# A change to a kernel

A Trainium2 kernel in raw Bass for eight cores. Each change is traced through the code before it is run; then its result is given, and at the end why.

## The inputs

From the reference program:

~~~python
D_MODEL = 1024
BATCH = 2
SEQ = 8192
DEPTH = 2
N_MIXERS = 2
CONV_WIDTH = 31
POOL_WINDOWS = (2, 4, 8, 16)
N_POOL_GROUPS = len(POOL_WINDOWS)
POOL_GROUP_DIM = D_MODEL // N_POOL_GROUPS
D_FF = ((8 * D_MODEL // 3 + 255) // 256) * 256
N_ADA = 6
EPS = 1e-6
N_CONV_LAYERS = (DEPTH + 1) // 2
N_POOL_LAYERS = DEPTH // 2
def setup_inputs(seed: int = 0) -> dict:
    key = jax.random.key(seed)
    ks = iter(jax.random.split(key, 32))
    D, F = D_MODEL, D_FF
    nrm = lambda shape, s: jax.random.normal(next(ks), shape, jnp.float32) * s
    return {
        "x": nrm((BATCH, SEQ, D), 1.0),
        "c": nrm((BATCH, D), 1.0),
        "ada_w": nrm((DEPTH, D, N_ADA * D), 0.5 * D ** -0.5),
        "ada_b": nrm((DEPTH, N_ADA * D), 0.01),
        "norm_mix_g": 1.0 + nrm((DEPTH, D), 0.02),
        "norm_ffn_g": 1.0 + nrm((DEPTH, D), 0.02),
        "conv_w1": nrm((N_CONV_LAYERS, D, 2 * D), D ** -0.5),
        "conv_b1": nrm((N_CONV_LAYERS, 2 * D), 0.01),
        "conv_wdw": nrm((N_CONV_LAYERS, CONV_WIDTH, D), CONV_WIDTH ** -0.5),
        "conv_bdw": nrm((N_CONV_LAYERS, D), 0.01),
        "conv_ln_g": 1.0 + nrm((N_CONV_LAYERS, D), 0.02),
        "conv_ln_b": nrm((N_CONV_LAYERS, D), 0.01),
        "conv_w2": nrm((N_CONV_LAYERS, D, D), D ** -0.5),
        "conv_b2": nrm((N_CONV_LAYERS, D), 0.01),
        "pool_w": nrm((N_POOL_LAYERS, N_POOL_GROUPS, POOL_GROUP_DIM, POOL_GROUP_DIM), POOL_GROUP_DIM ** -0.5),
        "pool_ls": 1.0 + nrm((N_POOL_LAYERS, D), 0.02),
        "ffn_w_gate": nrm((DEPTH, D, F), D ** -0.5),
        "ffn_w_up": nrm((DEPTH, D, F), D ** -0.5),
        "ffn_w_down": nrm((DEPTH, F, D), F ** -0.5),
        "final_g": 1.0 + nrm((D,), 0.02),
    }
~~~

## The kernel

This version passes the check below. Parts that the changes do not touch are left out, as marked.

~~~python
import numpy as np
import contextlib
import concourse.bass as bass
import concourse.mybir as mybir
from concourse.bass_utils import run_bass_kernel_spmd
F32 = mybir.dt.float32
BF16 = mybir.dt.bfloat16
U8 = mybir.dt.uint8
AF = mybir.ActivationFunctionType
ALU = mybir.AluOpType
DSIZE = {F32: 4, BF16: 2, U8: 1}
D = 1024
NCH = 8
FF = 2816
NFC = 22
KW = 31
TOK = 2048
PH = 8
HB = 6
NB = HB + TOK // PH
NT = NB * PH
TB0 = [0, 54, 106, 158, 210]
TNB = [54, 52, 52, 52, 52]
NTL = len(TB0)
TILES = list(range(NTL))
SKIP = {"a1": 0, "a3": 4, "f0": 4, "pm": 4, "f1": 6, "fin": 6}
NG = 8
NM = 5
TAP = NG * NM
PIECES = [(0, 4), (4, 4), (8, 4), (12, 4), (16, 3), (19, 3)]
NP = len(PIECES)
NF = 4
NMAX = PH * max(TNB)
EPS = 1e-6
ADA_BLK = 512
N_ADA_BLK = 6 * D // ADA_BLK
POOL_W = (2, 4, 8, 16)
QB = [12, 13, 13, 13, 13]
BANDC = PH * (13 + 3 * 12 + 3 * 2)
PV = {}
# ... lines 41 to 45 left out
NPV = _o
class Ev:
    def __init__(self, sem, keys, step=1):
        self.sem = sem
        self.at = {k: step * (i + 1) for i, k in enumerate(keys)}
def blocks(k, j):
    lo = SKIP[k] if j == 0 else 0
    return TB0[j] + lo, TNB[j] - lo
def ncols(k, j):
    return PH * blocks(k, j)[1]
def spread(groups, steps):
    out, s = [], 0
    for g in range(groups):
        k = -(-(steps - s) // (groups - g))
        out.append(list(range(s, s + k)))
        s += k
    return out
PE_LEN = {"mods": 5, "bw": 5, "st": 8, "pw1": 16, "conv": 3, "pw2": 8, "g": 8, "u": 8, "dn": 4, "q": 3, "mix": 5}
CHAIN_LEN = {"st": 0, "rt": 32, "rc": 8, "sc": 5, "ln": 7, "q": 9, "mix": 8, "sq": 3, "xb": 3, "y": 4, "mods": 6}
def weave(base, *tracks):
    out = []
    for n, (t, lo, hi) in enumerate([(base, 0, 1)] + list(tracks)):
        w = [(PE_LEN if n == 0 else CHAIN_LEN).get(s[0], 0) for s in t]
        total, at = max(1, sum(w)), 0
        for s, v in zip(t, w):
            out.append((lo + (hi - lo) * (at + (v / 2 if n == 0 else 0)) / total, n, s))
            at += v
    return [s for _, _, s in sorted(out, key=lambda v: v[:2])]
def sq(k, j):
    return [("sq", k, j, c) for c in range(NCH)]
def norm(k, j):
    return [("st", k, j), ("rt", k, j), ("rc", k, j)] + [("sc", k, j, c) for c in range(NCH)]
def lnorm(j):
    return [("st", "a3", j), ("rt", "a3", j), ("rc", "a3", j)] + [("ln", j, c) for c in range(NCH)]
def with_squares(steps, k, j):
    out = []
    for c, s in enumerate(steps):
        out += [s] + ([("sq", k, j, c - 1)] if c else [])
    return out + [("sq", k, j, NCH - 1)]
def ffn_unit(unit, before, k=None):
    dn = [("dn",) + before + (do,) for do in range(NCH)] if before else []
    dn = with_squares(dn, k, before[2]) if k else dn
    if not unit:
        return dn
    out = []
    for fi, share in enumerate(spread(PIECES[unit[1]][1], len(dn))):
        out += [("g",) + unit + (fi,), ("u",) + unit + (fi,)] + [dn[i] for i in share]
    return out
def first_order():
    out = sq("a1", 0) + [("st", "a1", 0), ("rt", "a1", 0), ("rc", "a1", 0), ("mods", 2), ("mods", 3), ("der", 0, "mix")]
    out += [("sc", "a1", 0, c) for c in range(NCH)]
    for j in TILES:
        steps = [("pw1", oc, j) for oc in range(4)]
        for oc in range(4 if j == 0 else 0):
            steps.insert(2 * oc + 1, ("mask", oc))
        if j == 0:
            nxt = sq("a1", 1) + norm("a1", 1)
            steps = [("mods", 0), ("mods", 1), ("der", 0, "sh"), ("bw", 0)] + steps[:4] + [("bw", 1)] + steps[4:]
            out += steps[:8] + nxt[:9] + steps[8:11] + nxt[9:11] + steps[11:] + nxt[11:]
        elif j + 1 < NTL:
            nxt = sq("a1", j + 1) + norm("a1", j + 1)
            out += nxt[:8] + steps[:1] + nxt[8:11] + steps[1:2] + nxt[11:14] + steps[2:3] + nxt[14:17] + steps[3:] + nxt[17:]
        else:
            out += steps
    base = [(oc, j) for oc in range(4, NCH) for j in TILES]
    after = {i: [] for i in range(len(base))}
    for c, at in enumerate(((1, 2), (3, 4), (5, 6), (8, 9), (10, 11), (13, 14), (18, 19))):
        for g in range(NG):
            after[at[g // 4]].append(("conv", c, g))
    for c, at in ((2, 3), (3, 5), (4, 7), (5, 10), (6, 12), (7, 15)):
        for q in range(4):
            after[at + q // 2].append(("cm", c, q))
    for i in range(4, 9):
        after[1 + 4 * (i - 4)] += [("mods", i), ("ada", i + 1)]
    after[5].append(("der", 0, "gm"))
    for i, t in enumerate([("xb", j, c) for j in TILES for c in range(NCH)]):
        after[8 + i // 4].append(t)
    out += [("cm", c, q) for c in range(2) for q in range(4)]
    for i, (oc, j) in enumerate(base):
        out += [("bw", oc // 2)] if j == 0 and oc % 2 == 0 else []
        out += [("pw1", oc, j)] + ([("mask", oc)] if j == 0 else []) + after[i]
    return out + [("conv", NCH - 1, g) for g in range(NG)]
def order():
# ... lines 129 to 151 left out
    before = units[-1]
# ... lines 153 to 168 left out
        steps = ffn_unit(unit, before, k)
# ... lines 170 to 184 left out
        before = unit
# ... lines 186 to 201 left out
def build_nc():
    nc = bass.Bass("TRN2", target_bir_lowering=False)
    x_d = nc.dram_tensor("x", [128, NCH, NT], F32, kind="ExternalInput").ap()
    pv_d = nc.dram_tensor("pv", [128, NPV], F32, kind="ExternalInput").ap()
    adaw_d = nc.dram_tensor("adaw", [2, N_ADA_BLK, 128, NCH * ADA_BLK], F32, kind="ExternalInput").ap()
    w1_d = nc.dram_tensor("w1", [4, 128, NCH * 512], F32, kind="ExternalInput").ap()
    wv_d = nc.dram_tensor("wv", [128, NCH * TAP * PH], F32, kind="ExternalInput").ap()
    w2_d = nc.dram_tensor("w2", [128, NCH * D], F32, kind="ExternalInput").ap()
    wg_d = nc.dram_tensor("wg", [2, 128, NCH * FF], F32, kind="ExternalInput").ap()
    wu_d = nc.dram_tensor("wu", [2, 128, NCH * FF], F32, kind="ExternalInput").ap()
    wd_d = nc.dram_tensor("wd", [2, 128, NFC * D], F32, kind="ExternalInput").ap()
    pw_d = nc.dram_tensor("pw", [128, 4 * 2 * 256], F32, kind="ExternalInput").ap()
    band_d = nc.dram_tensor("band", [128, 4 * BANDC], F32, kind="ExternalInput").ap()
    y_d = nc.dram_tensor("y", [128, NCH, TOK], F32, kind="ExternalOutput").ap()
    with contextlib.ExitStack() as st:
        SB_BYTES = 212480
        sb = st.enter_context(nc.sbuf_tensor("sb", [128, SB_BYTES], U8))
        ps = st.enter_context(nc.psum_tensor("ps", [128, 4096], F32))
        cur = [0]
        def carve(nbytes):
            a = cur[0]
            cur[0] = a + (nbytes + 63) // 64 * 64
            assert cur[0] <= SB_BYTES, ("SBUF overflow", cur[0])
            return a
        def view(off, shape, dt):
            n = int(np.prod(shape)) * DSIZE[dt]
            a = sb[:, off:off + n].bitcast(dt)
            if len(shape) == 2:
                a = a.rearrange("p (a b) -> p a b", a=shape[0])
            elif len(shape) == 3:
                a = a.rearrange("p (a b c) -> p a b c", a=shape[0], b=shape[1])
            return a
        def cols(buf, n):
            return buf[:, :n].rearrange("p (s b) -> p s b", s=PH)
        X = view(carve(NCH * NT * 4), [NCH, NT], F32)
        UV_off = carve(NCH * NT * 2)
        UV = view(UV_off, [NCH, PH, NB], BF16)
        PVS = view(carve(NPV * 4), [NPV], F32)
        MOD = view(carve(2 * 48 * 4), [2, 48], F32)
        DER = view(carve(2 * 6 * 8 * 4), [2, 6, 8], F32)
        CACT = view(carve(8 * 2), [8], BF16)
        CSIL = view(carve(8 * 4), [8], F32)
        SHB = view(carve(8 * 2), [8], BF16)
        B1E = view(carve(16 * 4), [16], F32)
        EQ = view(carve(16 * 2), [16], BF16)
        ONESD = view(carve(128 * 2), [128], BF16)
        EPSB = view(carve(4), [1], F32)
        RS = [view(carve(NMAX * 4), [NMAX], F32) for _ in range(2)]
        TB = [view(carve(NMAX * 4), [NMAX], F32) for _ in range(2)]
        SG = [view(carve(NMAX * 4), [NMAX], F32) for _ in range(2)]
        SLOT = 3 * NCH * NF * 128 * 2
        SQ_BYTES = NCH * 416 * 2
        HA_off = carve(NCH * NT * 2)
        HA = view(HA_off, [NCH, NT], BF16)
        SQF = view(HA_off + SLOT, [NCH, 416], BF16)
        MEAN = view(HA_off + SLOT + SQ_BYTES, [416], F32)
# ... lines 258 to 261 left out
        SQA = view(R_off + NCH * D * 2, [NCH, 416], BF16)
        CM_off = R_off + NCH * D * 2
        CM = [view(CM_off + i * TAP * 256, [TAP, 16, PH], BF16) for i in range(2)]
        UP_off = CM_off + 2 * TAP * 256
        UP = [view(UP_off + i * NG * NB * 2, [NG, NB], BF16) for i in range(3)]
# ... lines 267 to 275 left out
        PW = view(P_off, [4, 2, 256], BF16)
        BAND = view(P_off + 4096, [4, BANDC], BF16)
        Q = [view(P_off + 4096 + 3520 + i * D * 2, [D], BF16) for i in range(5)]
        SQP = view(P_off + 4096 + 3520 + 5 * D * 2, [NCH, 416], BF16)
        assert 4 * BANDC * 2 <= 3520 and 4096 + 3520 + 5 * D * 2 + SQ_BYTES <= SLOT
        ADA_off = carve(NCH * ADA_BLK * 2)
        ADA = view(ADA_off, [NCH, ADA_BLK], BF16)
        ADA4 = [view(o, [NCH, ADA_BLK], BF16) for o in (UV_off + 4 * NT * 2, ADA_off, HA_off, HA_off + NCH * ADA_BLK * 2)]
        HM = view(ADA_off, [NCH, 416], BF16)
        Z_off = carve(2 * NF * 416 * 2)
        Z = [view(Z_off + i * NF * 416 * 2, [NF, 416], BF16) for i in range(2)]
        WV = view(Z_off, [NCH * TAP, PH], BF16)
        PSB = [ps[:, b * 512:(b + 1) * 512] for b in range(8)]
        def pv(name, i=0, n=1):
            return PVS[:, PV[name] + i: PV[name] + i + n]
        def mod_vec(L, v):
            return MOD[:, L, v * 8:(v + 1) * 8]
        def xv(k, j, c):
            t = X[:, c, PH * TB0[j]:PH * (TB0[j] + TNB[j])].rearrange("p (s b) -> p s b", s=PH)
            return t[:, :, TNB[j] - blocks(k, j)[1]:]
        def uv(k, j, c):
            b0, nb = blocks(k, j)
            return UV[:, c, :, b0:b0 + nb]
        ALL = order()
        def of(*kinds):
            return [s for s in ALL if s[0] in kinds]
        PAIR = of("pw1", "g")
        PAIR_I = {s: i for i, s in enumerate(PAIR)}
        OUT = of("conv", "pw2", "dn", "mix")
        OUT_I = {s: i for i, s in enumerate(OUT)}
        ONE = [s for s in ALL if s[0] in ("mods", "bw") or s[:2] == ("st", "a3") or s[0] == "q" and s[3] == 0]
        ONE_I = {s: i for i, s in enumerate(ONE)}
        ZERO = [s for s in ALL if s[0] == "st" or s[0] == "q" and s[3] == 1]
        ZERO_I = {s: i for i, s in enumerate(ZERO)}
        TBS = [s for s in of("sc", "ln") if s[1] != "a1"]
        TBS_I = {s: i for i, s in enumerate(TBS)}
        STS = of("st")
        UNITS = []
# ... lines 314 to 316 left out
        UNIT_I = {u: i for i, u in enumerate(UNITS)}
        RING = [(L, p) for L in (0, 1) for p in range(NP)]
        def sem(name):
            return st.enter_context(nc.semaphore(name))
        d_pv = sem("d_pv")
        d_x = [sem("d_x%d" % j) for j in TILES]
        d_ada4 = [sem("d_ada4_%d" % i) for i in range(4)]
        d_ada = sem("d_ada")
        d_wv = sem("d_wv")
        d_w1 = [sem("d_w1_%d" % i) for i in range(4)]
# ... lines 327 to 349 left out
        dve_const = Ev(sem("dve_const"), range(4))
# ... lines 351 to 364 left out
        def slot_of(L, p):
            return RING.index((L, p)) % 3
        def ring_need(L, p):
            return 16 * (RING.index((L, p)) // 3 + 1)
        def sq_buf(k):
            return {"a1": SQ1, "a3": SQA, "pm": SQP}.get(k, SQF)
        def rs_buf(k):
            return RS[1] if k in ("a3", "pm") else RS[0]
        def last_use(k, j):
            return {"a3": ("ln", j, NCH - 1), "fin": ("y", j, NCH - 1)}.get(k, ("sc", k, j, NCH - 1))
        def b1_col(oc, gate):
            return B1E[:, 4 * (oc // 2) + 2 * gate + oc % 2:][:, :1]
        def pair_banks(s):
            i = PAIR_I[("g",) + s[1:] if s[0] == "u" else s] % 2
            return PSB[2 + 2 * i], PSB[3 + 2 * i]
        def out_bank(s):
            return PSB[6 + OUT_I[s] % 2]
        def part(j, i):
            if i < 0:
                return 0, PH * 2, Q[0]
            return (PH * 2 if j == 0 else 0) + i * PH * QB[j], PH * QB[j], Q[(1 + 4 * j + i) % 5]
        def band_own(j, i, g, lo=0):
            rows = PH * QB[j]
            o = 0 if j else PH * 13 + PH * 12 * (0 if i else 1 + lo)
            return BAND[:rows, g, o:o + rows]
        def band_past(j, i, g):
            o = PH * (13 + 3 * 12) + 16 * (2 if (j, i) == (0, 0) else 1 if j == 0 or (j, i) == (1, 0) else 0)
            return BAND[:part(*past(j, i))[1], g, o:o + 16]
        def past(j, i):
            return (j, i - 1) if i or j == 0 else (j - 1, 3)
        with nc.Block() as block:
            @block.sync
            def _(e):
                def up_load(c):
                    e.wait_ge(dve_u.sem, dve_u.at["pw1", c, NTL - 1])
                    e.wait_ge(dve_mask.sem, dve_mask.at["mask", c])
                    if c == 0:
                        e.wait_ge(pe_stat.sem, pe_stat.at["st", "a1", NTL - 1])
                    if c >= 3:
                        e.wait_ge(d_v[c % 3], 16 * NG * (c // 3))
                    for g in range(NG):
                        e.dma_start(out=UP[c % 3][:, g, :],
                                    in_=UV[16 * g:16 * (g + 1), c].rearrange("p s b -> p (s b)")).then_inc(d_up[c % 3], 16)
                def v_store(c):
                    for g in range(NG):
                        e.wait_ge(act_v.sem, act_v.at["conv", c, g])
                        if g == 0:
                            e.wait_ge(d_up[c % 3], 16 * NG * (c // 3 + 1))
                        e.dma_start(out=UV[16 * g:16 * (g + 1), c, :, 4:NB], in_=UP[c % 3][:, g, 4:NB]).then_inc(d_v[c % 3], 16)
                e.dma_start(out=PVS, in_=pv_d).then_inc(d_pv, 16)
                for j in TILES:
                    if j == 1:
                        e.wait_ge(d_ada4[1], 16)
                    if j in (2, 3):
                        e.wait_ge(d_w1[j - 2], 16)
                    a, b = PH * TB0[j], PH * (TB0[j] + TNB[j])
                    e.dma_start(out=X[:, :, a:b], in_=x_d[:, :, a:b]).then_inc(d_x[j], 16)
                up_load(0)
                for c in range(1, NCH):
                    up_load(c)
                    v_store(c - 1)
                v_store(NCH - 1)
                for j in TILES:
                    b0, nb = blocks("fin", j)
                    a = PH * (b0 - HB)
                    if j in (0, NTL - 1):
                        for c in range(NCH):
# ... lines 432 to 439 left out
            def _(e):
                def ada(i):
                    L, b = divmod(i, N_ADA_BLK)
                    src = adaw_d[L, b].rearrange("p (k c) -> p k c", k=NCH)
                    if i < 4:
                        e.dma_start(out=ADA4[i], in_=src).then_inc(d_ada4[i], 16)
                        return
                    if i == 4:
                        e.wait_ge(pe_mod.sem, pe_mod.at["mods", 1])
                    else:
                        e.wait_ge(pe_mod.sem, pe_mod.at["mods", i - 1])
                    e.dma_start(out=ADA, in_=src).then_inc(d_ada, 16)
                def w1(b):
                    if b == 3:
                        e.wait_ge(pe_pw1.sem, pe_pw1.at["pw1", 3, NTL - 1])
                    e.dma_start(out=W1[b], in_=w1_d[b].rearrange("p (k c) -> p k c", k=NCH)).then_inc(d_w1[b], 16)
                def w2(h):
                    e.wait_ge(pe_pw1.sem, pe_pw1.at["pw1", 7 if h else 1, NTL - 1])
                    if h == 1:
                        e.wait_ge(d_v[(NCH - 1) % 3], 16 * NG * ((NCH - 1) // 3 + 1))
                    a = NCH // 2
                    e.dma_start(out=W2[:, a * h:a * (h + 1), :],
                                in_=w2_d[:, a * h * D:a * (h + 1) * D].rearrange("p (k c) -> p k c", k=a)).then_inc(d_w2[h], 16)
                def weights(L, p):
# ... lines 464 to 467 left out
                    if r == 0:
                        e.wait_ge(pe_pw1.sem, pe_pw1.at["pw1", NCH - 1, NTL - 1])
                    elif r == 1:
                        for c in range(NCH - 3, NCH):
                            e.wait_ge(d_v[c % 3], 16 * NG * (c // 3 + 1))
                        e.wait_ge(pe_out.sem, pe_out.at["conv", NCH - 1, NG - 1])
                    elif r == 2:
                        e.wait_ge(pe_out.sem, pe_out.at["pw2", NTL - 1, NCH - 1])
                        e.wait_ge(pe_stat.sem, pe_stat.at["st", "a3", NTL - 1])
                    elif r == 7:
                        e.wait_ge(pe_out.sem, pe_out.at["mix", NTL - 1, NCH - 1])
                        e.wait_ge(pe_stat.sem, pe_stat.at["st", "pm", NTL - 1])
                    else:
                        e.wait_ge(pe_out.sem, pe_out.at[("dn",) + RING[r - 3] + (NTL - 1, NCH - 1)])
                    off = NCH * 128 * f0
                    e.dma_start(out=g[:, :, :nf * 128],
                                in_=wg_d[L, :, off:off + NCH * nf * 128].rearrange("p (k c) -> p k c", k=NCH)).then_inc(d_rg[0][s], 16)
                    e.dma_start(out=u[:, :, :nf * 128],
                                in_=wu_d[L, :, off:off + NCH * nf * 128].rearrange("p (k c) -> p k c", k=NCH)).then_inc(d_rg[1][s], 16)
                    e.dma_start(out=d[:, :nf, :],
                                in_=wd_d[L, :, f0 * D:(f0 + nf) * D].rearrange("p (f c) -> p f c", f=nf)).then_inc(d_rg[2][s], 16)
                ada(2)
                ada(3)
                e.wait_ge(d_x[0], 16)
                w1(0)
                ada(0)
                ada(1)
                e.wait_ge(d_x[1], 16)
                w1(1)
                e.wait_ge(d_x[NTL - 1], 16)
                e.dma_start(out=WV, in_=wv_d.rearrange("p (a r) -> p a r", r=PH)).then_inc(d_wv, 16)
                w1(2)
                ada(4)
                w1(3)
                w2(0)
                for s in ALL:
                    if s[0] == "ada":
                        ada(s[1])
                    elif s[0] == "w2":
                        w2(s[1])
# ... lines 508 to 514 left out
            def _(e):
                def out_free(s):
                    i = OUT_I[s]
                    if i >= 2:
                        t = OUT[i - 2]
                        if t[0] == "conv":
                            e.wait_ge(act_v.sem, act_v.at[t])
                        else:
                            e.wait_ge(dve_x.sem, dve_x.at[t])
                def pair_free(s):
                    i = PAIR_I[s]
                    if i >= 2:
                        t = PAIR[i - 2]
                        if t[0] == "pw1":
                            e.wait_ge(dve_u.sem, dve_u.at[t])
                        else:
                            e.wait_ge(dve_z.sem, dve_z.at[("u",) + t[1:]])
                def one_free(s):
                    i = ONE_I[s]
                    if i:
                        t = ONE[i - 1]
                        if t[0] == "mods":
                            e.wait_ge(dve_mod.sem, dve_mod.at[t])
                        elif t[0] == "bw":
                            e.wait_ge(dve_b1.sem, dve_b1.at[t])
                        elif t[0] == "q":
                            e.wait_ge(act_q.sem, act_q.at[t])
                        else:
                            e.wait_ge(dve_var.sem, dve_var.at[t[2], 1])
                def zero_free(s):
                    i = ZERO_I[s]
                    if i:
                        t = ZERO[i - 1]
                        if t[0] == "q":
                            e.wait_ge(act_q.sem, act_q.at[t])
                        elif t[1] == "a3":
                            e.wait_ge(act_mean.sem, act_mean.at[t[2]])
                        else:
                            e.wait_ge(act_rt.sem, act_rt.at[("rt",) + t[1:]])
                def mods(s):
                    i = s[1]
                    if i < 4:
                        e.wait_ge(d_ada4[i], 16)
                        w = ADA4[i]
                    else:
                        e.wait_ge(d_ada, 16 * (i - 3))
                        w = ADA
                    one_free(s)
                    for jj in range(4):
                        for kc in range(NCH):
                            m = e.matmul(PSB[1][:, jj:jj + 1], w[:, kc, jj * 128:(jj + 1) * 128],
                                         CACT[:, kc:kc + 1], start=kc == 0, stop=kc == NCH - 1)
                    m.then_inc(pe_mod.sem, 1)
                def shift_bias(s):
                    b = s[1]
                    e.wait_ge(d_w1[b], 16)
                    e.wait_ge(dve_der.sem, dve_der.at[0, "sh"])
                    one_free(s)
                    for jj in range(4):
                        for kc in range(NCH):
                            m = e.matmul(PSB[1][:, jj:jj + 1], W1[b][:, kc, jj * 128:(jj + 1) * 128], SHB[:, kc:kc + 1],
                                         start=kc == 0, stop=kc == NCH - 1)
                    m.then_inc(pe_bw.sem, 1)
                def stat(s):
                    _, k, j = s
                    n = ncols(k, j)
                    if (k, j) == ("a1", 0):
                        e.wait_ge(dve_const.sem, 4)
                    zero_free(s)
                    if k == "a3":
                        one_free(s)
                        for c in range(NCH):
                            e.wait_ge(act_sq.sem, act_sq.at["sq", k, j, c])
                            e.matmul(cols(PSB[0], n), ONESD, uv(k, j, c), start=c == 0, stop=c == NCH - 1)
                    bank = PSB[1] if k == "a3" else PSB[0]
                    for c in range(NCH):
                        e.wait_ge(act_sq.sem, act_sq.at["sq", k, j, c])
                        m = e.matmul(bank[:, :n], ONESD, sq_buf(k)[:, c, :n], start=c == 0, stop=c == NCH - 1)
                    m.then_inc(pe_stat.sem, 1)
                def pw1(s):
                    _, oc, j = s
                    n = ncols("a1", j)
                    a = PH * TB0[j]
                    w = W1[oc // 2]
                    jj = oc % 2
                    if j == 0:
                        e.wait_ge(d_w1[oc // 2], 16)
                    pair_free(s)
                    pa, pg = pair_banks(s)
                    for kc in range(NCH):
                        if oc == 0:
                            e.wait_ge(dve_h.sem, dve_h.at["sc", "a1", j, kc])
                        e.matmul(pa[:, :n], w[:, kc, jj * 128:(jj + 1) * 128], HA[:, kc, a:a + n],
                                 start=kc == 0, stop=kc == NCH - 1)
# ... lines 609 to 612 left out
                def conv(s):
                    _, c, g = s
                    if g == 0:
                        e.wait_ge(d_up[c % 3], 16 * NG * (c // 3 + 1))
                        e.wait_ge(dve_cm.sem, dve_cm.at["cm", c, 3])
                    out_free(s)
                    n = NB - 4
                    for m_ in range(NM):
                        m = e.matmul(out_bank(s)[:, :n], CM[c % 2][:, g * NM + m_].rearrange("p a r -> p (a r)"),
                                     UP[c % 3][:, g, 4 - m_:NB - m_], start=m_ == 0, stop=m_ == NM - 1)
                    m.then_inc(pe_out.sem, 1)
# ... lines 624 to 636 left out
                def gate(s):
                    _, L, p, j, fi = s
                    k = "f%d" % L
                    n = ncols(k, j)
                    pair_free(s)
                    if j == 0 and fi == 0:
                        e.wait_ge(d_rg[0][slot_of(L, p)], ring_need(L, p))
                    for kc in range(NCH):
                        if p == 0 and fi == 0:
                            e.wait_ge(act_tb.sem, act_tb.at["sc", k, j, kc])
                        m = e.matmul(cols(pair_banks(s)[0], n), ring[slot_of(L, p)][0][:, kc, fi * 128:(fi + 1) * 128],
                                     uv(k, j, kc), start=kc == 0, stop=kc == NCH - 1)
                    m.then_inc(pe_g.sem, 1)
                def up(s):
                    _, L, p, j, fi = s
                    k = "f%d" % L
                    n = ncols(k, j)
                    if j == 0 and fi == 0:
                        e.wait_ge(d_rg[1][slot_of(L, p)], ring_need(L, p))
                    for kc in range(NCH):
                        m = e.matmul(cols(pair_banks(s)[1], n), ring[slot_of(L, p)][1][:, kc, fi * 128:(fi + 1) * 128],
                                     uv(k, j, kc), start=kc == 0, stop=kc == NCH - 1)
                    m.then_inc(pe_u.sem, 1)
# ... lines 660 to 673 left out
                def q(s):
# ... lines 675 to 688 left out
                    m.then_inc(pe_q.sem, 1)
                def mix(s):
                    _, j, co = s
                    n = ncols("f1", j)
# ... lines 693 to 732 left out
            def _(e):
                def square(s):
                    _, k, j, c = s
                    n = ncols(k, j)
                    if c == 0:
# ... lines 738 to 741 left out
                        if k == "a1":
                            e.wait_ge(d_x[j], 16)
                        if k == "a3" and j == 0:
                            e.wait_ge(pe_out.sem, pe_out.at["conv", NCH - 1, NG - 1])
                        if k == "f0" and j == 0:
                            e.wait_ge(pe_pw1.sem, pe_pw1.at["pw1", NCH - 1, NTL - 1])
                        if k == "pm" and j == 0:
                            e.wait_ge(pe_out.sem, pe_out.at["dn", 0, NP - 2, NTL - 1, NCH - 1])
# ... lines 750 to 755 left out
                    if k == "f1":
                        e.wait_ge(dve_x.sem, dve_x.at["mix", j, c])
                    if k == "fin":
                        e.wait_ge(dve_x.sem, dve_x.at["dn", 1, NP - 1, j, c])
                    src = uv(k, j, c) if k == "a3" else xv(k, j, c)
                    e.activation(cols(sq_buf(k)[:, c], n), src, AF.Square).then_inc(act_sq.sem, 1)
                def root(s):
# ... lines 763 to 766 left out
                    i = same.index(s)
                    e.wait_ge(pe_stat.sem, pe_stat.at["st", k, j])
                    if i:
                        t = last_use(*same[i - 1][1:])
# ... lines 771 to 782 left out
                def normed(s):
                    _, k, j, c = s
                    n = ncols(k, j)
                    L = 1 if k in ("pm", "f1") else 0
                    mix = k == "pm"
                    gm = DER[:, L, 0 if mix else 3, :]
                    sh = mod_vec(L, 0 if mix else 3)
                    e.wait_ge(dve_tb.sem, dve_tb.at[s])
                    src = cols(TB[TBS_I[s] % 2], n)
                    dst = uv(k, j, c)
                    if k == "pm":
                        if c == 0 and j:
                            e.wait_ge(pe_q.sem, pe_q.at["q", j - 1, 3, 1])
                        a = 0
                        if j == 0:
                            a = PH * 2
                            e.activation(cols(HM[:, c], a), src[:, :, 0:2], AF.Identity, bias=sh[:, c:c + 1],
                                         scale=gm[:, c:c + 1])
                            src = src[:, :, 2:]
                        src = src.rearrange("p s (i b) -> p s i b", i=4)
                        dst = HM[:, c, a:a + 4 * PH * QB[j]].rearrange("p (i s b) -> p s i b", i=4, s=PH)
                    e.activation(dst, src, AF.Identity, bias=sh[:, c:c + 1], scale=gm[:, c:c + 1]).then_inc(act_tb.sem, 1)
                def ln(s):
                    _, j, c = s
                    n = ncols("a3", j)
                    e.wait_ge(dve_tb.sem, dve_tb.at[s])
                    e.activation(uv("a3", j, c), cols(TB[TBS_I[s] % 2], n), AF.Silu, bias=pv("lnb", c),
                                 scale=pv("lng", c)).then_inc(act_tb.sem, 1)
                def sg_free(s):
                    i = PAIR_I[s]
                    if i >= 2:
                        t = PAIR[i - 2]
                        if t[0] == "pw1":
                            e.wait_ge(dve_u.sem, dve_u.at[t])
                        else:
                            e.wait_ge(dve_z.sem, dve_z.at[("u",) + t[1:]])
                    return SG[i % 2]
                def sigmoid(s):
                    _, oc, j = s
                    n = ncols("a1", j)
                    sg = sg_free(s)
                    e.wait_ge(pe_pw1.sem, pe_pw1.at[s])
                    if j == 0 and oc % 2 == 0:
                        e.wait_ge(dve_b1.sem, dve_b1.at["bw", oc // 2])
                    e.activation(sg[:, :n], pair_banks(s)[1][:, :n], AF.Sigmoid, bias=b1_col(oc, 1)).then_inc(act_sg.sem, 1)
                def gate(s):
                    n = ncols("f%d" % s[1], s[3])
                    sg = sg_free(s)
                    e.wait_ge(pe_g.sem, pe_g.at[s])
                    e.activation(sg[:, :n], pair_banks(s)[0][:, :n], AF.Silu).then_inc(act_sg.sem, 1)
                def conv(s):
                    _, c, g = s
                    n = NB - 4
                    e.wait_ge(pe_out.sem, pe_out.at[s])
                    e.activation(UP[c % 3][:, g, 4:NB], out_bank(s)[:, :n], AF.Identity,
                                 bias=pv("bdw", c * NG + g)).then_inc(act_v.sem, 1)
                def x_bias(s):
                    _, j, c = s
                    if (j, c) == (0, 0):
                        e.wait_ge(dve_der.sem, dve_der.at[0, "gm2"])
                    e.wait_ge(dve_h.sem, dve_h.at["sc", "a1", j, c])
                    e.activation(xv("f0", j, c), xv("f0", j, c), AF.Identity, bias=DER[:, 0, 2, c:c + 1]).then_inc(act_xb.sem, 1)
                def q(s):
                    _, j, i, h = s
                    _, rows, buf = part(j, i)
                    e.wait_ge(pe_q.sem, pe_q.at[s])
                    if j:
                        e.wait_ge(pe_out.sem, pe_out.at["mix", j - 1, NCH - 1])
                    e.copy(buf[:rows, h * 512:(h + 1) * 512], PSB[1 - h][:rows, :]).then_inc(act_q.sem, 1)
                e.wait_ge(d_pv, 16)
                e.activation(CSIL, pv("c", 0, 8), AF.Silu).then_inc(act_csil.sem, 1)
                e.wait_ge(dve_const.sem, 3)
                for s in ALL:
                    if s[0] == "sq":
                        square(s)
                    elif s[0] == "rt":
                        root(s)
                    elif s[0] == "sc" and s in TBS_I:
                        if s == ("sc", "f0", 0, 0):
                            e.wait_ge(dve_der.sem, dve_der.at[0, "ffn"])
                        if s == ("sc", "pm", 0, 0):
                            e.wait_ge(dve_der.sem, dve_der.at[1, "gf"])
                        normed(s)
                    elif s[0] == "ln":
                        ln(s)
                    elif s[0] == "pw1":
                        sigmoid(s)
                    elif s[0] == "g":
                        gate(s)
                    elif s[0] == "conv":
                        conv(s)
                    elif s[0] == "xb":
                        x_bias(s)
                    elif s[0] == "q":
                        q(s)
            @block.vector
            def _(e):
                def mod(s):
                    L, b = divmod(s[1], N_ADA_BLK)
                    e.wait_ge(pe_mod.sem, pe_mod.at[s])
                    e.tensor_tensor(MOD[:, L, 4 * b:4 * b + 4], PSB[1][:, 0:4], pv("adab", L * 48 + 4 * b, 4),
                                    ALU.add).then_inc(dve_mod.sem, 1)
                def derive(s):
                    _, L, which = s
                    b = {"sh": 1, "mix": 3, "gm": 5, "ffn": 9, "gf": 11}[which]
                    e.wait_ge(dve_mod.sem, dve_mod.at["mods", L * N_ADA_BLK + b])
                    if which == "sh":
                        e.tensor_copy(SHB, mod_vec(0, 0)).then_inc(dve_der.sem, 1)
                    elif which == "mix":
                        e.scalar_tensor_tensor(DER[:, L, 0, :], mod_vec(L, 1), 1.0, pv("nmg", L * 8, 8), ALU.add,
                                               ALU.mult).then_inc(dve_der.sem, 1)
# ... lines 894 to 903 left out
                def bias(s):
                    b = s[1]
                    e.wait_ge(pe_bw.sem, pe_bw.at[s])
                    e.tensor_tensor(B1E[:, 4 * b:4 * b + 4], PSB[1][:, 0:4], pv("b1", 4 * b, 4), ALU.add).then_inc(dve_b1.sem, 1)
                def recip(s):
                    _, k, j = s
                    n = ncols(k, j)
                    rs = rs_buf(k)
                    if k == "a3":
                        e.wait_ge(act_mean.sem, act_mean.at[j])
                        e.tensor_tensor(rs[:, :n], MEAN[:, :n], MEAN[:, :n], ALU.mult).then_inc(dve_var.sem, 1)
                        e.wait_ge(dve_var.sem, dve_var.at[j, 0])
                        e.tensor_tensor(rs[:, :n], PSB[1][:, :n], rs[:, :n], ALU.subtract).then_inc(dve_var.sem, 1)
                    e.wait_ge(act_rt.sem, act_rt.at[s])
                    e.reciprocal(rs[:, :n // 2], rs[:, :n // 2])
                def recip_rest(s):
                    _, k, j = s
                    n = ncols(k, j)
                    rs = rs_buf(k)
                    e.reciprocal(rs[:, n // 2:n], rs[:, n // 2:n]).then_inc(dve_rs.sem, 1)
                def tb_free(s):
                    i = TBS_I[s]
                    if i >= 2:
                        e.wait_ge(act_tb.sem, act_tb.at[TBS[i - 2]])
                    return TB[i % 2]
                def scaled(s):
                    _, k, j, c = s
                    n = ncols(k, j)
                    if c == 0:
                        e.wait_ge(dve_rs.sem, dve_rs.at["rc", k, j])
                    tb = tb_free(s)
                    e.tensor_tensor(cols(tb, n), xv(k, j, c), cols(rs_buf(k), n), ALU.mult).then_inc(dve_tb.sem, 1)
                def modulated(s):
                    _, k, j, c = s
                    n = ncols(k, j)
                    a = PH * TB0[j]
                    if c == 0:
                        e.wait_ge(dve_rs.sem, dve_rs.at["rc", k, j])
                        if j == 0:
                            e.wait_ge(dve_der.sem, dve_der.at[0, "mix"])
                    e.scalar_tensor_tensor(cols(HA[:, c, a:a + n], n), xv(k, j, c), DER[:, 0, 0, c:c + 1], cols(rs_buf(k), n),
                                           ALU.mult, ALU.mult).then_inc(dve_h.sem, 1)
                def ln(s):
                    _, j, c = s
                    n = ncols("a3", j)
                    if c == 0:
                        e.wait_ge(dve_rs.sem, dve_rs.at["rc", "a3", j])
                    tb = tb_free(s)
                    e.tensor_tensor(cols(tb, n), uv("a3", j, c), cols(MEAN, n), ALU.subtract).then_inc(dve_cen.sem, 1)
                    e.wait_ge(dve_cen.sem, dve_cen.at[s])
                    e.tensor_tensor(tb[:, :n], tb[:, :n], rs_buf("a3")[:, :n], ALU.mult).then_inc(dve_tb.sem, 1)
                def glu(s):
                    _, oc, j = s
                    n = ncols("a1", j)
                    e.wait_ge(act_sg.sem, act_sg.at[s])
                    e.scalar_tensor_tensor(uv("a1", j, oc), cols(pair_banks(s)[0], n), b1_col(oc, 0),
                                           cols(SG[PAIR_I[s] % 2], n), ALU.add, ALU.mult).then_inc(dve_u.sem, 1)
                def mask(s):
                    c = s[1]
                    e.wait_ge(dve_u.sem, dve_u.at["pw1", c, 0])
                    e.tensor_scalar(UV[:, c, :, 0:HB], UV[:, c, :, 0:HB], pv("mask"), None, ALU.mult).then_inc(dve_mask.sem, 1)
                def conv_matrices(s):
                    _, c, q = s
                    n = TAP // 4
                    if c == 0 and q == 0:
                        e.wait_ge(d_wv, 16)
                    if c >= 2:
                        e.wait_ge(pe_out.sem, pe_out.at["conv", c - 2, NG - 1])
                    w = WV[:, c * TAP + q * n:c * TAP + (q + 1) * n, :]
                    e.tensor_tensor(CM[c % 2][:, q * n:(q + 1) * n],
                                    w.rearrange("p a (o r) -> p a o r", o=1).to_broadcast([128, n, 16, PH]),
                                    EQ.rearrange("p (o c r) -> p o c r", o=1, r=1).to_broadcast([128, n, 16, PH]),
                                    ALU.mult).then_inc(dve_cm.sem, 1)
                def product(s):
                    _, L, p, j, fi = s
                    n = ncols("f%d" % L, j)
                    z = Z[UNIT_I[L, p, j] % 2]
                    if s == ("u", 0, 0, 0, 0):
                        e.wait_ge(dve_cm.sem, dve_cm.at["cm", NCH - 1, 3])
                    e.wait_ge(pe_u.sem, pe_u.at[s])
                    g = ("g",) + s[1:]
                    e.wait_ge(act_sg.sem, act_sg.at[g])
                    e.tensor_tensor(z[:, fi, :n], pair_banks(s)[1][:, :n], SG[PAIR_I[g] % 2][:, :n],
                                    ALU.mult).then_inc(dve_z.sem, 1)
                def update(s, k, j, c, gate):
                    n = ncols(k, j)
                    e.wait_ge(pe_out.sem, pe_out.at[s])
                    e.scalar_tensor_tensor(xv(k, j, c), cols(out_bank(s), n), gate, xv(k, j, c), ALU.mult,
                                           ALU.add).then_inc(dve_x.sem, 1)
                def final(s):
                    _, j, c = s
                    n = ncols("fin", j)
                    if c == 0:
                        e.wait_ge(dve_rs.sem, dve_rs.at["rc", "fin", j])
                    e.wait_ge(act_sq.sem, act_sq.at["sq", "fin", j, c])
                    e.scalar_tensor_tensor(xv("fin", j, c), xv("fin", j, c), pv("fing", c), cols(RS[0], n), ALU.mult,
                                           ALU.mult).then_inc(dve_y.sem, 1)
                e.memset(ONESD, 1.0 / D).then_inc(dve_const.sem, 1)
                e.memset(EPSB, EPS).then_inc(dve_const.sem, 1)
                e.wait_ge(d_pv, 16)
                e.tensor_copy(EQ, pv("eq", 0, 16)).then_inc(dve_const.sem, 1)
                e.wait_ge(act_csil.sem, 1)
                e.tensor_copy(CACT, CSIL).then_inc(dve_const.sem, 1)
                for s in ALL:
                    if s[0] == "mods":
                        mod(s)
                    elif s[0] == "bw":
                        bias(s)
                    elif s[0] == "der":
                        derive(s)
                    elif s[0] == "rt":
                        recip(s)
                    elif s[0] == "rc":
                        recip_rest(s)
                    elif s[0] == "sc":
                        scaled(s) if s in TBS_I else modulated(s)
                    elif s[0] == "ln":
                        ln(s)
                    elif s[0] == "pw1":
                        glu(s)
                    elif s[0] == "mask":
                        mask(s)
                    elif s[0] == "cm":
                        conv_matrices(s)
                    elif s[0] == "pw2":
                        if s[2] == 0:
                            e.wait_ge(dve_der.sem, dve_der.at[0, "gm"])
                        e.wait_ge(act_xb.sem, act_xb.at[("xb",) + s[1:]])
                        update(s, "f0", s[1], s[2], DER[:, 0, 1, s[2]:s[2] + 1])
                    elif s[0] == "u":
                        product(s)
                    elif s[0] == "dn":
                        _, L, p, j, do = s
                        if j == 0 and do == 0 and p == 0:
                            e.wait_ge(dve_der.sem, dve_der.at[L, "gf"])
                        update(s, "f%d" % L, j, do, DER[:, L, 4, do:do + 1])
                    elif s[0] == "mix":
                        if s[2] == 0:
                            e.wait_ge(dve_der.sem, dve_der.at[1, "gm2"])
# ... lines 1043 to 1046 left out
def _chunked(v):
    v = np.asarray(v, np.float32)
    lead = v.shape[:-1]
    n = v.shape[-1] // 128
    return np.moveaxis(v.reshape(lead + (n, 128)), -1, 0)
def _kmajor(w):
    K, N = w.shape
    return np.ascontiguousarray(w.reshape(K // 128, 128, N).transpose(1, 0, 2))
def _pool_band(w, nb0, nb, seq_start):
    t0, t1 = (np.arange(n)[None, :] * PH + np.arange(PH)[:, None] for n in (nb0, nb))
    t0, t1 = t0.reshape(-1) - PH * nb0, t1.reshape(-1)
    out = (np.arange(2)[None, :] * PH + np.arange(PH)[:, None]).reshape(-1)
    past = ((out[None, :] - t0[:, None]) < w).astype(np.float32) / w
    gap = t1[None, :] - t1[:, None]
    own = ((gap >= 0) & (gap < w)) / np.where(seq_start, np.minimum(w, t1 + 1), w)[None, :]
    own = own.astype(np.float32) - (gap == 0)
    return past * (0.0 if seq_start else 1.0), own.astype(np.float32)
def _bf16(a):
    u = np.ascontiguousarray(a, np.float32).view(np.uint32).astype(np.uint64)
    u = (u + 0x7FFF + ((u >> 16) & 1)) >> 16 << 16
    return u.astype(np.uint32).view(np.float32)
def prepare_inputs(x, c, ada_w, ada_b, norm_mix_g, norm_ffn_g, conv_w1, conv_b1, conv_wdw, conv_bdw,
# ... lines 1069 to 1072 left out
    B, S, _ = x.shape
# ... lines 1074 to 1096 left out
    def piece_major(w):
        parts = []
        for (f0, nf) in PIECES:
            parts.append(_kmajor(w[:, f0 * 128:(f0 + nf) * 128]).reshape(128, -1))
        return np.concatenate(parts, axis=1)
# ... lines 1102 to 1119 left out
    for core in range(n_cores):
# ... lines 1121 to 1132 left out
        def put(name, arr):
            arr = np.asarray(arr, f).reshape(128, -1)
            pvv[:, PV[name]:PV[name] + arr.shape[1]] = arr
# ... lines 1136 to 1152 left out
def untile(y):
    out = np.empty((TOK // PH, PH, D), np.float32)
    for j in TILES:
        b0, nb = blocks("fin", j)
        a = b0 - HB
        out[a:a + nb] = y[:, :, PH * a:PH * (a + nb)].reshape(128, NCH, PH, nb).transpose(3, 2, 1, 0).reshape(nb, PH, D)
    return out.reshape(TOK, D)
def assemble(results, B, S):
    per_seq = S // TOK
    out = np.empty((B, S, D), np.float32)
    for core, r in enumerate(results):
        b = core // per_seq
        k = core % per_seq
        out[b, k * TOK:(k + 1) * TOK] = untile(r["y"])
    return out
_NC_CACHE = {}
def kernel(**inputs):
    x = inputs["x"]
    B, S, _ = x.shape
    in_maps = prepare_inputs(**inputs)
    if 0 not in _NC_CACHE:
        _NC_CACHE[0] = build_nc()
    res = run_bass_kernel_spmd(_NC_CACHE[0], in_maps, core_ids=list(range(8)))
    return assemble(res.results, B, S)
~~~

## The check

Each version is built for the chip and then run in the instruction-level simulator with its race detector on. The run must end, and the outputs must be finite and agree with the reference within bounds. A version can fail by a data race, a semaphore race, a deadlock, NaN or inf, wrong values, a read of memory that it has not written, or a refusal by the build. The simulator fills memory that was never written with NaN and refuses most reads of bytes that still belong to an earlier tile.

## Change 1, to the kernel above

~~~diff
--- before.py
+++ after.py
@@ -92,16 +92,17 @@
         out += [("g",) + unit + (fi,), ("u",) + unit + (fi,)] + [dn[i] for i in share]
     return out
 def first_order():
-    out = sq("a1", 0) + [("st", "a1", 0), ("rt", "a1", 0), ("rc", "a1", 0), ("mods", 2), ("mods", 3), ("der", 0, "mix")]
+    out = sq("a1", 0) + [("mods", 2), ("st", "a1", 0), ("rt", "a1", 0), ("rc", "a1", 0), ("mods", 3), ("der", 0, "mix")]
     out += [("sc", "a1", 0, c) for c in range(NCH)]
     for j in TILES:
         steps = [("pw1", oc, j) for oc in range(4)]
-        for oc in range(4 if j == 0 else 0):
-            steps.insert(2 * oc + 1, ("mask", oc))
         if j == 0:
             nxt = sq("a1", 1) + norm("a1", 1)
-            steps = [("mods", 0), ("mods", 1), ("der", 0, "sh"), ("bw", 0)] + steps[:4] + [("bw", 1)] + steps[4:]
-            out += steps[:8] + nxt[:9] + steps[8:11] + nxt[9:11] + steps[11:] + nxt[11:]
+            out += nxt[:8] + [("pw1", 0, 0), ("pw1", 1, 0)] + nxt[8:11] + [("mods", 0), ("mods", 1), ("der", 0, "sh"), ("bw", 0)]
+        elif j == 1:
+            out += norm("a1", 1)[3:] + [("mask", 0), ("mask", 1)] + steps[:2] + sq("a1", 2) + [("bw", 1)]
+            nxt = norm("a1", 2)
+            out += [("pw1", 2, 0), ("mask", 2), ("pw1", 3, 0), ("mask", 3)] + nxt[:3] + steps[2:3] + nxt[3:7] + steps[3:] + nxt[7:]
         elif j + 1 < NTL:
             nxt = sq("a1", j + 1) + norm("a1", j + 1)
             out += nxt[:8] + steps[:1] + nxt[8:11] + steps[1:2] + nxt[11:14] + steps[2:3] + nxt[14:17] + steps[3:] + nxt[17:]
@@ -414,9 +415,9 @@
                 e.dma_start(out=PVS, in_=pv_d).then_inc(d_pv, 16)
                 for j in TILES:
                     if j == 1:
+                        e.wait_ge(d_ada4[3], 16)
+                    if j == 2:
                         e.wait_ge(d_ada4[1], 16)
-                    if j in (2, 3):
-                        e.wait_ge(d_w1[j - 2], 16)
                     a, b = PH * TB0[j], PH * (TB0[j] + TNB[j])
                     e.dma_start(out=X[:, :, a:b], in_=x_d[:, :, a:b]).then_inc(d_x[j], 16)
                 up_load(0)
@@ -487,12 +488,11 @@
                     e.dma_start(out=d[:, :nf, :],
                                 in_=wd_d[L, :, f0 * D:(f0 + nf) * D].rearrange("p (f c) -> p f c", f=nf)).then_inc(d_rg[2][s], 16)
                 ada(2)
+                e.wait_ge(d_x[0], 16)
                 ada(3)
-                e.wait_ge(d_x[0], 16)
                 w1(0)
                 ada(0)
                 ada(1)
-                e.wait_ge(d_x[1], 16)
                 w1(1)
                 e.wait_ge(d_x[NTL - 1], 16)
                 e.dma_start(out=WV, in_=wv_d.rearrange("p (a r) -> p a r", r=PH)).then_inc(d_wv, 16)
~~~

### Trace

1. The hunks in order.
 - `first_order`, opening: `("mods", 2)` moves from after `("rc", "a1", 0)` to before `("st", "a1", 0)`. Touches PSB[1], CACT, ADA4[2], `pe_mod`, `dve_mod`.
 - `first_order`, j == 0 and the new j == 1 branch: `pw1` (0,0) and (1,0) come before `mods` 0 and 1, `der sh` and `bw` 0. `pw1` (2,0) and (3,0) and all masks move to j == 1. Touches UV chunks 0 to 3, PSB[1] to PSB[5], SG, B1E.
 - Sync queue: x tile 1 waits for `d_ada4[3]`, tile 2 for `d_ada4[1]`; the `d_w1` waits before tiles 2 and 3 go.
 - Weight-load queue: `ada(3)` goes after the wait on `d_x[0]`; the wait on `d_x[1]` before `w1(1)` goes.

2. The new order, by hand. Opening: `sq a1 0` ×8, `mods 2`, `st/rt/rc a1 0`, `mods 3`, `der mix`, `sc a1 0` ×8. At j = 0: `sq a1 1` ×8, `pw1 (0,0)`, `pw1 (1,0)`, `st/rt/rc a1 1`, `mods 0`, `mods 1`, `der sh`, `bw 0`. At j = 1: `sc a1 1` ×8, masks 0 and 1, `pw1 (0,1)`, `pw1 (1,1)`, `sq a1 2` ×8, `bw 1`, `pw1 (2,0)`, mask 2, `pw1 (3,0)`, mask 3, `st/rt/rc a1 2`, `pw1 (2,1)`, `sc a1 2` 0 to 3, `pw1 (3,1)`, `sc a1 2` 4 to 7. From j = 2 the old branch resumes. No step of tiles 0 to 2 is lost or doubled. `order` is partly left out; the list is taken to come out of it as `first_order` gives it.

3. `mods 2` on the PE. It executes `e.wait_ge(d_ada4[i], 16)` with i = 2, then `one_free(s)`. ONE keeps `mods`, `bw`, `st a3` and half of the `q` steps, so `mods 2` has ONE_I 0 and `if i:` gives no wait. Its matmuls then read `CACT[:, kc:kc + 1]`. Who writes CACT, and what orders that write before this read? DVE writes it with `e.tensor_copy(CACT, CSIL).then_inc(dve_const.sem, 1)`, the fourth increment, after waiting for `d_pv` and `act_csil`.

4. The only printed PE wait on `dve_const` stands in `stat`: `if (k, j) == ("a1", 0): e.wait_ge(dve_const.sem, 4)`. Formerly `st a1 0` was the first PE step in ALL, so that wait covered every later `mods`. Now `mods 2` is the first PE step and the wait follows it. `squares` are ACT work and put nothing on the PE.

5. Could `d_ada4[2]` carry the order indirectly? `ada(2)` is the first call on its queue, and for i < 4 the function does a plain `dma_start(...).then_inc(d_ada4[i], 16)` with no wait on DVE or ACT. The DMA's completion says nothing about CACT. The Trainium skill's overview says that the engines run in parallel and meet only through semaphores, so PE and DVE have no order here. The head of the PE's loop is among the left-out lines; the guard in `stat`, asking for exactly 4, is the only one printed. On the printed lines this is an unordered write and read of CACT in SBUF.

6. Would the read see unwritten bytes in practice? `ada(2)` moves 128 × 4096 fp32, 2 MiB. CACT waits for the small `pv` load, a Silu on 8 columns, and a few small DVE operations. The DMA page puts the fixed cost near 2 µs and adds time per byte, so 2 MiB should take several microseconds more than `pv`. The value is therefore probably present when `mods 2` reads it, and NaN is unlikely; the missing order remains for a race detector.

7. `pw1 (0,0)` before `bw 0`. On ACT, `sigmoid` has `if j == 0 and oc % 2 == 0: e.wait_ge(dve_b1.sem, dve_b1.at["bw", oc // 2])`, so (0,0) needs `bw` 0. DVE runs in the order of ALL: `glu (0,0)` starts with `e.wait_ge(act_sg.sem, act_sg.at[s])`, and `bias` for `bw 0`, which raises `dve_b1`, comes after `glu (0,0)`, `glu (1,0)`, both reciprocals of tile 1, two `mod` steps and `der sh`. Does anything break this? ACT waits for DVE's `bw 0`; DVE waits for ACT's sigmoid before it can reach `bw 0`. Both queues stop there. PE stops as well, at `mods 1`, whose `one_free` needs DVE's add for `mods 0`. The cycle holds on every schedule, given the list of step 2.

8. `bw 1` comes before `pw1 (2,0)` in the j == 1 branch, so the same wait would be met there. The cycle is confined to oc 0.

9. Sync queue. x tile 1 waits for `d_ada4[3]`, which is issued after `d_x[0]`; x tile 2 waits for `d_ada4[1]`, issued after `w1(0)` and `ada(0)`, none of which needs tile 1 or 2. `WV` waits for the last x tile, which follows without further waits. No cycle between the two queues. The removed `d_w1` and `d_x[1]` waits stand before loads into other buffers: the x loads write X and `w1(1)` writes its own block, whose consumers still wait for `d_w1[oc // 2]` and `d_x[j]`. These removals only shift bandwidth.

10. ADA4 buffers. ADA4[2] and ADA4[3] lie in HA; the first writer of HA there, `modulated` of tile 0, waits for `der mix`, which waits for `mods 3`, still before it. ADA4[0] lies in UV from byte 4 × 2096 × 2, chunks 4 and 5; the early `glu` writes touch chunks 0 and 1. No overlap.

11. Banks. `mods 2` writes PSB[1] while `st a1 0` writes PSB[0]; both are TensorE writes. PSB[1] is read by DVE's `mod` behind `pe_mod`, and the next `mods 3` waits for `dve_mod` of `mods 2`. The pair banks follow PAIR's own order through `pair_free`, so moving (2,0) after (0,1) renumbers the waits consistently. Mask 0 still waits for `dve_u.at["pw1", 0, 0]`, and `up_load` still waits for the masks.

12. Ranking. Two faults stand. The CACT read at `mods 2` is met first in time: it is the PE's first step, well before any engine reaches `pw1 (0,0)`, and no printed semaphore path orders it. The hang of step 7 is certain too, but comes afterwards, when the run stops making progress. With a race detector watching accesses, the forecast is a data race on CACT, with the deadlock as the alternative if the unprinted head of the PE's loop holds a wait on `dve_const`, or if races are reported only after a completed run.

Verdict before the run: it fails with a data race (chance of passing: 2 in 100).

### Result

The version failed with a data race.

~~~text
RaceCondition: Single-core race (core 0)
READ(sb) without proper synchronization with prior op WRITE(sb) which is DVE instruction #4, but this READ is only synchronized with DVE instructions through #0.
Prior Instruction I-12516 : DVE TensorCopy out=[dt.bfloat16@sb_set+51264:[[106240, 128], [1, 8]]] in=[dt.float32@sb_set+25648:[[53120, 128], [1, 8]]]  update:S[dve_const]++1
Current Instruction I-433 :  PE Matmult out=[dt.float32@ps_set+512:[[4096, 128], [1, 1]]] in=[dt.bfloat16@sb_set+51264:[[106240, 128], [1, 1]], dt.bfloat16@sb_set+56768:[[106240, 128], [1, 128]]] start_tensor_calc=True stop_tensor_calc=False tile_size=(128, 128) tile_position=(0, 0) 
~~~

## Trying a fix

Steps 3 to 5 found the reported race: `mods 2` (PE I-433) reads CACT without the guard in `stat`, while DVE I-12516, the fourth `dve_const` increment, writes it. Step 7's deadlock needs cure too. A repair needs count 4 before `mods 2`, and `bw 0` before `pw1 (0,0)`.

~~~diff
--- before.py
+++ after.py
@@ -99,5 +99,5 @@
         if j == 0:
             nxt = sq("a1", 1) + norm("a1", 1)
-            out += nxt[:8] + [("pw1", 0, 0), ("pw1", 1, 0)] + nxt[8:11] + [("mods", 0), ("mods", 1), ("der", 0, "sh"), ("bw", 0)]
+            out += nxt[:11] + [("mods", 0), ("mods", 1), ("der", 0, "sh"), ("bw", 0), ("pw1", 0, 0), ("pw1", 1, 0)]
         elif j == 1:
             out += norm("a1", 1)[3:] + [("mask", 0), ("mask", 1)] + steps[:2] + sq("a1", 2) + [("bw", 1)]
@@ -557,4 +557,6 @@
                         e.wait_ge(d_ada4[i], 16)
                         w = ADA4[i]
+                        if i == 2:
+                            e.wait_ge(dve_const.sem, 4)
                     else:
                         e.wait_ge(d_ada, 16 * (i - 3))
~~~

The new wait covers the CACT write, and DVE reaches its fourth constant without anything from PE. With `bw 0` ahead, ACT's sigmoid finds B1E ready and DVE can go on to `glu`. Masks and the two `pw1` pairs keep the changed order. The remaining risk is a left-out wait or buffer overlap that assumed the old order; the printed waits show none, so a pass is likely. Chance of passing: 88 in 100.

The patched version passed the check.

The run confirms that the two edits together pass; the deadlock was never seen, and neither edit ran alone. By the code this is a cure, not run on a chip. "the two `pw1` pairs keep the changed order" is false: (0,0) and (1,0) now follow `bw 0`, which gives up their early matmuls. Only `sigmoid` and `glu` need `bw 0`, so those steps could be deferred instead. The wait in `stat` is now redundant.

## Why change 1 failed

The rule is the one step 5 takes from the Trainium skill's overview: a read that no semaphore orders after another engine's write of the same bytes is a real hazard. Before the change `st a1 0` was the PE's first step, and its wait protected every later `mods` as well. A chip could read stale CACT. That the 2 MiB load usually hides this is likely, not run.

The trace in hindsight. Steps 3 to 5 decided it and hold. Step 1's "all masks" is too wide: masks 4 to 7 stay in the loop over `base`, and masks 0 to 3 move, as step 2 lists them. The doubt of steps 5 and 12 about the left-out head of the PE's loop is settled: the message shows the read ordered through DVE instruction #0 only, so no wait there covers the fourth increment of `dve_const`. Step 2 rested on the partly unseen `order`, and step 6's timing was not measured. Step 7's cycle follows from the printed code but no run showed it, since the race came first; the patched version puts `bw 0` before `pw1 (0,0)` and so does not have it.

To carry over. When a step is moved ahead of the step that held an engine's only wait for shared constants, check which step on that engine now reads those constants first and whether the wait still precedes it.
